# Eight-expert feed-forward network: two matmuls with biases and a ReLU

A Trainium2 kernel in Tile, and a series of changes to it. Each change is traced through the code, then its result is given.

Each of eight experts computes relu(x·w1 + b1)·w2 + b2 from fp16 operands accumulated as fp32 in PSUM. Vector transposes `x` into `xT` and `b1` into `b1T`. PE runs a loop of `E + LAG` passes, doing the first layer of expert s in the `ph` banks and the second layer of expert s − 3 in the `po` banks. Scalar applies bias and ReLU into `hT` and evicts token block 0, Vector evicts token block 1, GpSimd issues the weight loads and grouped stores, and SP turns landed loads into units of `s_go` for PE. Nearly all of this lies in one hand-synchronised section ordered by `s_xT`, `s_ph`, `s_credit`, `s_po`, `s_out`, `s_go` and `s_last`.

## The reference

~~~python
import numpy as np
def setup_inputs():
    n_experts, capacity, hidden, expert_hidden = 8, 256, 512, 2048
    return {
        "x": np.random.randn(n_experts, capacity, hidden).astype(np.float32),
        "w1": np.random.randn(n_experts, hidden, expert_hidden).astype(np.float32),
        "w2": np.random.randn(n_experts, expert_hidden, hidden).astype(np.float32),
        "b1": np.random.randn(n_experts, expert_hidden).astype(np.float32),
        "b2": np.random.randn(n_experts, hidden).astype(np.float32),
    }
def reference(x: np.ndarray, w1: np.ndarray, w2: np.ndarray,
              b1: np.ndarray, b2: np.ndarray) -> np.ndarray:
    h = np.matmul(x, w1) + b1[:, np.newaxis, :]
    h = np.maximum(h, 0)
    return (np.matmul(h, w2) + b2[:, np.newaxis, :]).astype(np.float32)
import numpy as _np_drawn
_drawn = setup_inputs
def setup_inputs():
    _np_drawn.random.seed(5911908)
    return _drawn()
~~~

## The kernel

This version passes the check below.

~~~python
from contextlib import ExitStack
import concourse.bass as bass
import concourse.tile as tile
from concourse import bass_utils, mybir
from concourse._compat import with_exitstack
@with_exitstack
def kernel_body(
    ctx: ExitStack,
    tc: tile.TileContext,
    x: bass.AP,
    w1: bass.AP,
    w2: bass.AP,
    b1: bass.AP,
    b2: bass.AP,
    out: bass.AP,
):
    nc = tc.nc
    fp32 = mybir.dt.float32
    fp16 = mybir.dt.float16
    relu = mybir.ActivationFunctionType.Relu
    PE = mybir.EngineType.PE
    E, T, H = x.shape
    M = w1.shape[2]
    P = 128
    nTB = T // P
    nKC = H // P
    nJ = M // P
    half = nJ // 2
    FIRST = 12
    B = 32
    nB = P // B
    LAG = 3
    NW = 3
    NPH = 4
    GROUPS = {0: 4, 4: 2}
    HALVED = (E - 2, E - 1)
    X_LOADS = {2: 2, 4: 4}
    group_of = {first + i: (first, n) for first, n in GROUPS.items() for i in range(n)}
    def sbuf(name, shape, dtype):
        return ctx.enter_context(nc.sbuf_tensor(name, shape, dtype))
    def sem(name):
        return ctx.enter_context(nc.semaphore(name=name))
    ones1 = sbuf("ones1", [1, P], fp16)
    warm = sbuf("warm", [1, P], fp16)
    b2_sb = sbuf("b2_sb", [1, (LAG + E) * H], fp16)
    b1_rows = sbuf("b1_rows", [E * nB, M // nB], fp32)
    b1T = sbuf("b1T", [P, nJ * B + nB - 1], fp32)
    w1_sb = sbuf("w1_sb", [P, NW * nKC * M], fp16)
    w2_sb = sbuf("w2_sb", [P, NW * nJ * H], fp16)
    xT = sbuf("xT", [P, 2 * nKC * T], fp16)
    hT = sbuf("hT", [P, (LAG + 1) * nJ * T], fp16)
    x32 = [sbuf(f"x32_{e}", [P, nTB, H], fp32) for e in range(2)]
    x16 = {}
    for e in range(2):
        x16[e] = (sbuf(f"x_{e}", [P, nTB, H], fp16), 0, nTB)
    x_group = {}
    for first, n in X_LOADS.items():
        R = n * T // P
        x_group[first] = sbuf(f"x_{first}", [P, R, H], fp16)
        for i in range(n):
            x16[first + i] = (x_group[first], i * (P // n), R)
    results = {}
    for first, n in GROUPS.items():
        t = sbuf(f"out_{first}", [P, n * nTB, H], fp32)
        for i in range(n):
            results[first + i] = t
    results[E - 2], results[E - 1] = x32
    ph = ctx.enter_context(nc.psum_tensor("ph", [P, NPH, H], fp32))
    po = ctx.enter_context(nc.psum_tensor("po", [P, 2 * nTB * H], fp32))
    landed = {}
    def load(engine, key, **kw):
        landed[key] = sem(f"d_{key}")
        engine.dma_start(**kw).then_inc(landed[key], 16)
    s_b1 = sem("b1T")
    s_xT = sem("xT")
    s_ph = sem("ph")
    s_credit = sem("ph_free")
    s_po = sem("po")
    s_out = [sem(f"out{tb}") for tb in range(nTB)]
    s_go = sem("weights")
    s_last = sem("last_stores")
    nc.vector.sem_inc(s_last, 16 * len(HALVED))
    def transposes(e):
        t, p0, R = x16[e]
        n = R // nTB
        if e >= 2:
            first = max(f for f in X_LOADS if f <= e)
            nc.vector.wait_ge(landed[f"x{first}"], 16)
            nc.vector.wait_ge(s_ph, nJ * (e - 1))
        mine = xT[:, e % 2 * nKC * T : (e % 2 + 1) * nKC * T].rearrange("p (kc t) -> p kc t", kc=nKC)
        last = None
        for g in range(T // R // B):
            src = t[p0 + B * g : p0 + B * (g + 1)]
            for b in range(nB):
                block = src[:, :, b * (H // nB) : (b + 1) * (H // nB)].rearrange(
                    "p (n tb) (i kc) -> p tb kc n i", tb=nTB, kc=nKC)
                dst = mine[b * B : (b + 1) * B].rearrange(
                    "p kc (tb g i n) -> p tb g kc n i", tb=nTB, i=B, n=n)
                if n == 1:
                    last = nc.vector.transpose(out=dst[:, :, g, :, 0, :], in_=block[:, :, :, 0, :])
                    continue
                for tb in range(nTB):
                    last = nc.vector.transpose(out=dst[:, tb, g], in_=block[:, tb])
        return last
    nc.vector.memset(ones1[:], 1.0)
    tc.keep_in_program_order(nc.scalar.activation(out=warm[:], in_=ones1[:], func=relu))
    tc.keep_in_program_order(nc.scalar.dma_start(
        out=b1_rows[:], in_=b1.rearrange("e (b i) -> (e b) i", b=nB)))
    for e in range(2):
        nc.sync.dma_start(out=x32[e][:], in_=x[e].rearrange("(p tb) h -> p tb h", tb=nTB))
    nc.vector.tensor_copy(out=x16[0][0][:], in_=x32[0][:])
    transposes(0)
    tc.keep_in_program_order(nc.scalar.copy(out=x16[1][0][:], in_=x32[1][:]))
    section = ctx.enter_context(ExitStack())
    by_hand = section.enter_context(tc.tile_critical(
        sync_engine=mybir.EngineType.SP, no_gpsimd_drain=True))
    def load_x(first):
        n = X_LOADS[first]
        R = n * T // P
        load(nc.gpsimd, f"x{first}", out=x_group[first][:],
             in_=x[first : first + n].rearrange("e (p r) h -> (e p) r h", r=R))
    def load_w1(e):
        if e >= NW:
            nc.gpsimd.wait_ge(s_ph, nJ * (e - NW + 1))
        at = e % NW * nKC * M
        load(nc.gpsimd, f"w1_{e}",
             out=w1_sb[:, at : at + nKC * M].rearrange("p (kc m) -> p kc m", kc=nKC),
             in_=w1[e].rearrange("(p kc) m -> p kc m", kc=nKC))
    def load_w2(e):
        if e >= NW:
            nc.gpsimd.wait_ge(s_po, nTB * (e - NW + 1))
        dst = w2_sb[:, e % NW * nJ * H : (e % NW + 1) * nJ * H].rearrange("p (j h) -> p j h", j=nJ)
        src = w2[e].rearrange("(p j) h -> p j h", j=nJ)
        cuts = (0, FIRST, nJ) if e in HALVED else (0, nJ)
        for lo, hi in zip(cuts, cuts[1:]):
            load(nc.gpsimd, f"w2_{e}_{lo}", out=dst[:, lo:hi], in_=src[:, lo:hi])
    def flush(first):
        n = GROUPS[first]
        for tb in range(nTB):
            nc.gpsimd.wait_ge(s_out[tb], first + n)
        load(nc.gpsimd, f"out{first}", in_=results[first][:],
             out=out[first : first + n].rearrange("e (p r) h -> (e p) r h", r=n * nTB))
    load_w1(0)
    load(nc.gpsimd, "b2", out=b2_sb[:, LAG * H :],
         in_=b2.rearrange("e h -> (e h)").rearrange("(o f) -> o f", o=1))
    for s in range(1, E + LAG - 1):
        if s < E:
            if s in X_LOADS:
                load_x(s)
            load_w1(s)
        if s >= LAG:
            load_w2(s - LAG)
    load_w2(E - 1)
    tc.wait_critical_data_deps()
    for first in GROUPS:
        flush(first)
    nc.vector.sem_inc(s_last, -16 * len(HALVED))
    nc.vector.sem_inc(s_xT, 1)
    for b in range(nB):
        turned = nc.vector.transpose(
            out=b1T[b * B : (b + 1) * B, nB - 1 - b : nB - 1 - b + nJ * B],
            in_=b1_rows[:].rearrange("r (i j) -> r j i", j=nJ),
        )
    turned.then_inc(s_b1, 1)
    def evict(e, tb):
        engine = nc.vector if tb else nc.scalar
        copy = nc.vector.tensor_copy if tb else nc.scalar.copy
        first, n = group_of.get(e, (e, 1))
        rows = P // n
        at = (e - first) * rows
        engine.wait_ge(s_po, nTB * e + tb + 1)
        for k in range(n):
            bank = (e % 2 * nTB + tb) * H
            last = copy(out=results[e][at : at + rows, k * nTB + tb, :],
                        in_=po[k * rows : (k + 1) * rows, bank : bank + H])
        last.then_inc(s_out[tb], 1)
    for s in range(E + LAG):
        if s + 1 < E:
            transposes(s + 1).then_inc(s_xT, 1)
        if s >= LAG:
            evict(s - LAG, 1)
    nc.scalar.wait_ge(s_b1, 1)
    for s in range(E + LAG):
        if s < E:
            split = group_of.get(s, (s, 1))[1]
            if s > LAG:
                nc.scalar.wait_ge(s_po, nTB * (s - LAG))
            for j in range(nJ):
                mine = hT[:, s % (LAG + 1) * nJ * T : (s % (LAG + 1) + 1) * nJ * T]
                bias_at = j * B + s * nB + nB - 1
                nc.scalar.wait_ge(s_ph, nJ * s + j + 1)
                nc.scalar.activation(
                    out=mine.rearrange("p (tb j k i) -> p j tb k i", tb=nTB, j=nJ, k=split)[:, j],
                    in_=ph[:, j % NPH, 0:T].rearrange("p (tb i k) -> p tb k i", tb=nTB, k=split),
                    func=relu,
                    bias=b1T[:, bias_at : bias_at + 1],
                    scale=1.0,
                ).then_inc(s_credit, 1)
        if s >= LAG:
            evict(s - LAG, 0)
    for first in GROUPS:
        nc.scalar.wait_ge(landed[f"out{first}"], 16)
    def go(key, n=1):
        nc.sync.wait_ge(landed[key], 16)
        nc.sync.sem_inc(s_go, n)
    def store(e, p0, p1, engine):
        dst = out[e].rearrange("(p r) h -> p r h", r=nTB)
        engine.dma_start(out=dst[p0:p1], in_=results[e][p0:p1]).then_inc(s_last, 16)
    for s in range(E + LAG):
        if s == 0:
            nc.sync.wait_ge(landed["b2"], 16)
        if s < E:
            nc.sync.wait_ge(s_xT, s + 1)
            go(f"w1_{s}")
        e = s - LAG
        if e >= 2:
            for tb in range(nTB):
                nc.sync.wait_ge(s_out[tb], e - 1)
        if e >= 0 and e not in HALVED:
            go(f"w2_{e}_0", 2 * nTB)
        elif e == E - 2:
            go(f"w2_{e}_0")
            go(f"w2_{e}_{FIRST}", 2 * nTB - 1)
        elif e == E - 1:
            go(f"w2_{e}_0")
            for tb in range(nTB):
                nc.sync.wait_ge(s_out[tb], e)
            store(E - 2, 0, P, nc.sync)
            go(f"w2_{e}_{FIRST}", 2 * nTB - 1)
    for tb in range(nTB):
        nc.sync.wait_ge(s_out[tb], E)
    store(E - 1, 0, P, nc.sync)
    nc.tensor.sem_inc(s_credit, NPH)
    def take(s, n=1):
        nc.tensor.wait_ge(s, n).then_inc(s, -n)
    def at(value, most):
        return nc.tensor.snap(value.with_bounds(min_val=0, max_val=most))
    with nc.Fori(0, E + LAG, 1, engines=[PE]) as s:
        nc.tensor.wait_ge(s_credit, NPH)
        w_at = at(s % NW * (nKC * M), (NW - 1) * nKC * M)
        with nc.tensor.If(s < E):
            x_at = at(s % 2 * (nKC * T), nKC * T)
            take(s_go)
            with nc.Fori(w_at, w_at + nJ, half, engines=[PE]) as w_from:
                w_from = w_from.with_bounds(min_val=0, max_val=(NW - 1) * nKC * M + half)
                for j in range(half):
                    for kc in range(nKC):
                        last = nc.tensor.matmul(
                            ph[:, j % NPH, 0:T],
                            w1_sb[:, bass.ds(w_from + (kc * M + j), P, nJ)],
                            xT[:, bass.ds(x_at + kc * T, T)],
                            start=(kc == 0),
                            stop=(kc == nKC - 1),
                        )
                        if kc == 0:
                            last.wait_op(s_credit, j + 1, "sem-ge")
                    last.then_inc(s_ph, 1)
                nc.tensor.sem_inc(s_credit, -half)
        with nc.tensor.If(s >= LAG):
            t_at = at((s + 1) % (LAG + 1) * (nTB * H), LAG * nTB * H)
            with nc.Fori(t_at, t_at + nTB * H, H, engines=[PE]) as t:
                t = t.with_bounds(min_val=0, max_val=((LAG + 1) * nTB - 1) * H)
                nc.tensor.wait_ge(s_go, 1)
                bank = po[:, bass.ds((t % (2 * nTB * H)).with_bounds(min_val=0, max_val=(2 * nTB - 1) * H), H)]
                nc.tensor.matmul(bank, ones1[:], b2_sb[:, bass.ds(s * H, H)],
                                 start=True, stop=False)
                for j in range(nJ):
                    if j == FIRST:
                        nc.tensor.wait_ge(s_go, 2)
                    last = nc.tensor.matmul(
                        bank,
                        hT[:, bass.ds(t * (nJ * P // H) + j * P, P)],
                        w2_sb[:, bass.ds(w_at + j * H, H)],
                        start=False,
                        stop=(j == nJ - 1),
                    )
                last.then_inc(s_po, 1)
                nc.tensor.sem_inc(s_go, -2)
    section.close()
    landing = nc.sync.nop().wait_op(s_last, 16 * len(HALVED), "sem-ge")
    tc.add_manual_dep(landing.ins, by_hand.name, mybir.DependencyInfo(
        mybir.DependencyClass.NoSync, mybir.DependencyReason.DATA), reason="behind the section")
_INS = ['x', 'w1', 'w2', 'b1', 'b2']
_OUTS = [((8, 256, 512), 'float32')]
def kernel(**inputs):
    import numpy as _np
    import concourse.bacc as _bacc
    import concourse.tile as _tile
    from concourse import mybir as _mybir
    from concourse.bass_utils import run_bass_kernel_spmd as _run
    nc = _bacc.Bacc("TRN2", target_bir_lowering=False, num_devices=1)
    arrays, args = {}, []
    for name in _INS:
        a = _np.ascontiguousarray(inputs[name])
        if a.dtype.kind in "iu":
            a = a.astype(_np.int64)
        arrays[f"in_{name}_dram"] = a
        args.append(nc.dram_tensor(f"in_{name}_dram", a.shape, _mybir.dt.from_np(a.dtype), kind="ExternalInput").ap())
    for i, (shape, dtype) in enumerate(_OUTS):
        dt = _mybir.dt.from_np(_np.dtype(dtype))
        args.append(nc.dram_tensor(f"out_{i}_dram", shape, dt, kind="ExternalOutput").ap())
    with _tile.TileContext(nc) as tc:
        kernel_body(tc, *args)
    r = _run(nc, [arrays], core_ids=[0])
    got = tuple(r.results[0][f"out_{i}_dram"] for i in range(len(_OUTS)))
    return got[0]
~~~

## The check

Each version is built for the chip and then run in the instruction-level simulator with its race detector on. The run must end, and the outputs must be finite and agree with the reference within bounds. A version can fail by a data race (a PSUM bank conflict among them), a semaphore race, a deadlock, NaN or inf, wrong values, a read of memory that it has not written, or a refusal by the build. The simulator fills memory that was never written with NaN and refuses most reads of bytes that still belong to an earlier tile. Tile gives a tile its slot at its first write; tiles of one tag take their slots in the order in which the code first writes them, while other ready work may be reordered; a deadlock over slots is found when the kernel is built.

## Change 1, to the kernel above

~~~diff
--- before.py
+++ after.py
@@ -34,7 +34,7 @@
     NPH = 4
     GROUPS = {0: 4, 4: 2}
     HALVED = (E - 2, E - 1)
-    X_LOADS = {2: 2, 4: 4}
+    X_LOADS = {2: 4, 6: 2}
     group_of = {first + i: (first, n) for first, n in GROUPS.items() for i in range(n)}
     def sbuf(name, shape, dtype):
         return ctx.enter_context(nc.sbuf_tensor(name, shape, dtype))
@@ -43,8 +43,8 @@
     ones1 = sbuf("ones1", [1, P], fp16)
     warm = sbuf("warm", [1, P], fp16)
     b2_sb = sbuf("b2_sb", [1, (LAG + E) * H], fp16)
-    b1_rows = sbuf("b1_rows", [E * nB, M // nB], fp32)
-    b1T = sbuf("b1T", [P, nJ * B + nB - 1], fp32)
+    b1_rows = sbuf("b1_rows", [P, M // nB], fp32)
+    b1T = sbuf("b1T", [P, nJ * B], fp32)
     w1_sb = sbuf("w1_sb", [P, NW * nKC * M], fp16)
     w2_sb = sbuf("w2_sb", [P, NW * nJ * H], fp16)
     xT = sbuf("xT", [P, 2 * nKC * T], fp16)
@@ -80,6 +80,18 @@
     s_go = sem("weights")
     s_last = sem("last_stores")
     nc.vector.sem_inc(s_last, 16 * len(HALVED))
+    def rows_of(e):
+        return x16[e][2] // nTB, group_of.get(e, (e, 1))[1]
+    def by_row(e):
+        n, m = rows_of(e)
+        return n == 1 or m == 1 or n == m
+    def columns(e, ap):
+        n, m = rows_of(e)
+        if by_row(e) and n == m:
+            return ap.rearrange("p (k tb i) -> p tb k i", tb=nTB, k=m)
+        if by_row(e) and n > 1:
+            return ap.rearrange("p (n tb i) -> p tb i n", tb=nTB, n=n)
+        return ap.rearrange("p (tb i k) -> p tb k i", tb=nTB, k=m)
     def transposes(e):
         t, p0, R = x16[e]
         n = R // nTB
@@ -92,20 +104,23 @@
         for g in range(T // R // B):
             src = t[p0 + B * g : p0 + B * (g + 1)]
             for b in range(nB):
-                block = src[:, :, b * (H // nB) : (b + 1) * (H // nB)].rearrange(
-                    "p (n tb) (i kc) -> p tb kc n i", tb=nTB, kc=nKC)
-                dst = mine[b * B : (b + 1) * B].rearrange(
-                    "p kc (tb g i n) -> p tb g kc n i", tb=nTB, i=B, n=n)
-                if n == 1:
-                    last = nc.vector.transpose(out=dst[:, :, g, :, 0, :], in_=block[:, :, :, 0, :])
+                block = src[:, :, b * (H // nB) : (b + 1) * (H // nB)]
+                dst = mine[b * B : (b + 1) * B]
+                if by_row(e):
+                    last = nc.vector.transpose(
+                        out=dst.rearrange("p kc (r g i) -> p g kc r i", r=R, i=B)[:, g],
+                        in_=block.rearrange("p r (i kc) -> p kc r i", kc=nKC))
                     continue
                 for tb in range(nTB):
-                    last = nc.vector.transpose(out=dst[:, tb, g], in_=block[:, tb])
+                    last = nc.vector.transpose(
+                        out=dst.rearrange("p kc (tb g i n) -> p tb g kc n i", tb=nTB, i=B, n=n)[:, tb, g],
+                        in_=block.rearrange("p (n tb) (i kc) -> p tb kc n i", tb=nTB, kc=nKC)[:, tb])
         return last
     nc.vector.memset(ones1[:], 1.0)
     tc.keep_in_program_order(nc.scalar.activation(out=warm[:], in_=ones1[:], func=relu))
     tc.keep_in_program_order(nc.scalar.dma_start(
-        out=b1_rows[:], in_=b1.rearrange("e (b i) -> (e b) i", b=nB)))
+        out=b1_rows[:].rearrange("(b r) i -> b r i", b=nB)[:, 0:E],
+        in_=b1.rearrange("e (b i) -> b e i", b=nB)))
     for e in range(2):
         nc.sync.dma_start(out=x32[e][:], in_=x[e].rearrange("(p tb) h -> p tb h", tb=nTB))
     nc.vector.tensor_copy(out=x16[0][0][:], in_=x32[0][:])
@@ -156,12 +171,8 @@
         flush(first)
     nc.vector.sem_inc(s_last, -16 * len(HALVED))
     nc.vector.sem_inc(s_xT, 1)
-    for b in range(nB):
-        turned = nc.vector.transpose(
-            out=b1T[b * B : (b + 1) * B, nB - 1 - b : nB - 1 - b + nJ * B],
-            in_=b1_rows[:].rearrange("r (i j) -> r j i", j=nJ),
-        )
-    turned.then_inc(s_b1, 1)
+    nc.vector.transpose(
+        out=b1T[:], in_=b1_rows[:].rearrange("r (i j) -> r j i", j=nJ)).then_inc(s_b1, 1)
     def evict(e, tb):
         engine = nc.vector if tb else nc.scalar
         copy = nc.vector.tensor_copy if tb else nc.scalar.copy
@@ -182,16 +193,16 @@
     nc.scalar.wait_ge(s_b1, 1)
     for s in range(E + LAG):
         if s < E:
-            split = group_of.get(s, (s, 1))[1]
             if s > LAG:
                 nc.scalar.wait_ge(s_po, nTB * (s - LAG))
             for j in range(nJ):
                 mine = hT[:, s % (LAG + 1) * nJ * T : (s % (LAG + 1) + 1) * nJ * T]
-                bias_at = j * B + s * nB + nB - 1
+                bias_at = j * B + s
                 nc.scalar.wait_ge(s_ph, nJ * s + j + 1)
+                view = columns(s, ph[:, j % NPH, 0:T])
                 nc.scalar.activation(
-                    out=mine.rearrange("p (tb j k i) -> p j tb k i", tb=nTB, j=nJ, k=split)[:, j],
-                    in_=ph[:, j % NPH, 0:T].rearrange("p (tb i k) -> p tb k i", tb=nTB, k=split),
+                    out=mine.rearrange("p (tb j k i) -> p j tb k i", tb=nTB, j=nJ, k=view.shape[2])[:, j],
+                    in_=view,
                     func=relu,
                     bias=b1T[:, bias_at : bias_at + 1],
                     scale=1.0,
~~~

The change regroups the `x` loads, selects token order through `columns`, and replaces four bias transposes with one over a 128-partition `b1_rows`. Two things are to be checked: whether the DMA and transpose put each expert's bias at column `j * B + s` of `b1T` using only written rows of `b1_rows`, and whether `columns` gives `hT` the token order that `evict` and the stores assume.

`b1_rows` is an SBUF tensor of shape `[P, M // nB]`, so its first axis is the 128 partitions. The DMA's `out` applies `rearrange("(b r) i -> b r i", b=nB)` and `[:, 0:E]`, which splits that axis into b = 4 and r = 32. The Trainium skill, page "SBUF — State Buffer", says that an operand takes its partitions from dim 0 alone. Here dim 1 would step partitions too. Every other SBUF rearrange in the kernel keeps its partition axis whole; this view cannot be formed, and the build stops on it.

The intended transpose would put `b1[s, 16 * (32b + i) + j]` at row 32b + i, column `j * B + s`, which is right. It would also read rows 8 to 31 of each block, which no line writes. That second fault needs the transpose to run, so the build refusal is met first.

For `columns`, experts 2 and 3 read column (2k + tb)·32 + i as token 8i + 2k + tb, and 6 and 7 read (2n + tb)·64 + i as 4i + 2n + tb. The rest use token 2q + tb in column 128tb + q. All agree with `evict`.

Verdict: the build refuses it.

Result: the version was refused by the build.

~~~text
AssertionError: Cannot rearrange SBTensorHandle or PSumTensorHandle across different partitions
  line 314, in kernel: kernel_body(tc, *args)
  line 122, in kernel_body: out=b1_rows[:].rearrange("(b r) i -> b r i", b=nB)[:, 0:E],
~~~

## Change 2, to the kernel above

~~~diff
--- before.py
+++ after.py
@@ -34,7 +34,7 @@
     NPH = 4
     GROUPS = {0: 4, 4: 2}
     HALVED = (E - 2, E - 1)
-    X_LOADS = {2: 2, 4: 4}
+    X_LOADS = {2: 4, 6: 2}
     group_of = {first + i: (first, n) for first, n in GROUPS.items() for i in range(n)}
     def sbuf(name, shape, dtype):
         return ctx.enter_context(nc.sbuf_tensor(name, shape, dtype))
@@ -80,6 +80,18 @@
     s_go = sem("weights")
     s_last = sem("last_stores")
     nc.vector.sem_inc(s_last, 16 * len(HALVED))
+    def rows_of(e):
+        return x16[e][2] // nTB, group_of.get(e, (e, 1))[1]
+    def by_row(e):
+        n, m = rows_of(e)
+        return n == 1 or m == 1 or n == m
+    def columns(e, ap):
+        n, m = rows_of(e)
+        if by_row(e) and n == m:
+            return ap.rearrange("p (k tb i) -> p tb k i", tb=nTB, k=m)
+        if by_row(e) and n > 1:
+            return ap.rearrange("p (n tb i) -> p tb i n", tb=nTB, n=n)
+        return ap.rearrange("p (tb i k) -> p tb k i", tb=nTB, k=m)
     def transposes(e):
         t, p0, R = x16[e]
         n = R // nTB
@@ -92,15 +104,17 @@
         for g in range(T // R // B):
             src = t[p0 + B * g : p0 + B * (g + 1)]
             for b in range(nB):
-                block = src[:, :, b * (H // nB) : (b + 1) * (H // nB)].rearrange(
-                    "p (n tb) (i kc) -> p tb kc n i", tb=nTB, kc=nKC)
-                dst = mine[b * B : (b + 1) * B].rearrange(
-                    "p kc (tb g i n) -> p tb g kc n i", tb=nTB, i=B, n=n)
-                if n == 1:
-                    last = nc.vector.transpose(out=dst[:, :, g, :, 0, :], in_=block[:, :, :, 0, :])
+                block = src[:, :, b * (H // nB) : (b + 1) * (H // nB)]
+                dst = mine[b * B : (b + 1) * B]
+                if by_row(e):
+                    last = nc.vector.transpose(
+                        out=dst.rearrange("p kc (r g i) -> p g kc r i", r=R, i=B)[:, g],
+                        in_=block.rearrange("p r (i kc) -> p kc r i", kc=nKC))
                     continue
                 for tb in range(nTB):
-                    last = nc.vector.transpose(out=dst[:, tb, g], in_=block[:, tb])
+                    last = nc.vector.transpose(
+                        out=dst.rearrange("p kc (tb g i n) -> p tb g kc n i", tb=nTB, i=B, n=n)[:, tb, g],
+                        in_=block.rearrange("p (n tb) (i kc) -> p tb kc n i", tb=nTB, kc=nKC)[:, tb])
         return last
     nc.vector.memset(ones1[:], 1.0)
     tc.keep_in_program_order(nc.scalar.activation(out=warm[:], in_=ones1[:], func=relu))
@@ -163,8 +177,9 @@
         )
     turned.then_inc(s_b1, 1)
     def evict(e, tb):
-        engine = nc.vector if tb else nc.scalar
-        copy = nc.vector.tensor_copy if tb else nc.scalar.copy
+        by_vector = tb == 1 and e < E - LAG
+        engine = nc.vector if by_vector else nc.scalar
+        copy = nc.vector.tensor_copy if by_vector else nc.scalar.copy
         first, n = group_of.get(e, (e, 1))
         rows = P // n
         at = (e - first) * rows
@@ -174,7 +189,7 @@
             last = copy(out=results[e][at : at + rows, k * nTB + tb, :],
                         in_=po[k * rows : (k + 1) * rows, bank : bank + H])
         last.then_inc(s_out[tb], 1)
-    for s in range(E + LAG):
+    for s in range(E):
         if s + 1 < E:
             transposes(s + 1).then_inc(s_xT, 1)
         if s >= LAG:
@@ -182,22 +197,24 @@
     nc.scalar.wait_ge(s_b1, 1)
     for s in range(E + LAG):
         if s < E:
-            split = group_of.get(s, (s, 1))[1]
             if s > LAG:
                 nc.scalar.wait_ge(s_po, nTB * (s - LAG))
             for j in range(nJ):
                 mine = hT[:, s % (LAG + 1) * nJ * T : (s % (LAG + 1) + 1) * nJ * T]
                 bias_at = j * B + s * nB + nB - 1
                 nc.scalar.wait_ge(s_ph, nJ * s + j + 1)
+                view = columns(s, ph[:, j % NPH, 0:T])
                 nc.scalar.activation(
-                    out=mine.rearrange("p (tb j k i) -> p j tb k i", tb=nTB, j=nJ, k=split)[:, j],
-                    in_=ph[:, j % NPH, 0:T].rearrange("p (tb i k) -> p tb k i", tb=nTB, k=split),
+                    out=mine.rearrange("p (tb j k i) -> p j tb k i", tb=nTB, j=nJ, k=view.shape[2])[:, j],
+                    in_=view,
                     func=relu,
                     bias=b1T[:, bias_at : bias_at + 1],
                     scale=1.0,
                 ).then_inc(s_credit, 1)
         if s >= LAG:
             evict(s - LAG, 0)
+        if s >= E:
+            evict(s - LAG, 1)
     for first in GROUPS:
         nc.scalar.wait_ge(landed[f"out{first}"], 16)
     def go(key, n=1):
~~~

The change regroups the `x` loads, adds `columns` for token order, and moves the last `LAG` experts' `tb == 1` evictions from Vector to Scalar. Two things are to be checked: whether `columns` matches the column order that `transposes` writes for every expert, and whether each wait on `s_out[1]` identifies the finished evictions when Vector and Scalar both increment it.

`rows_of` gives (n, m) = (1, 4) for experts 0 and 1, (4, 4) for 2 and 3, (4, 2) for 4 and 5, and (2, 1) for 6 and 7. By rows, `transposes` puts token pR + r in column r·T/R + p, with R = 2n. The n = m view reads column (2k + tb)·32 + i as token 8i + 2k + tb, and the (2, 1) view reads (2n + tb)·64 + i as 4i + 2n + tb. The others hold token 2q + tb in column 128tb + q. `columns` matches `evict`.

Vector adds to `s_out[1]` for experts 0 to 4 and Scalar for 5 to 7. At e = 6, SP's `nc.sync.wait_ge(s_out[tb], e - 1)` asks for 5, meaning that expert 4 has left its banks. Scalar's `evict(5, 1)` needs only `s_po` at 12, which follows from SP's pass e = 5, where 4 sufficed.

Nothing orders that increment after Vector's `evict(4, 1)` or after SP's wait for 5. Scalar may supply the fifth count while Vector still copies expert 4's bank, which expert 6 then overwrites.

Verdict: it fails with a semaphore race.

Result: the version failed with a semaphore race.

~~~text
SemaphoreRace: Activation (I-505) increments semaphore 106:out1 from 5 to 6 and is not ordered after SP (I-564)'s wait for it >= 5, which can be met by DVE (I-215) (incremented it to 5) and also by this update: on hardware the wait may pass after either.
~~~

## Change 3, to the kernel above

~~~diff
--- before.py
+++ after.py
@@ -26,7 +26,7 @@
     nKC = H // P
     nJ = M // P
     half = nJ // 2
-    FIRST = 12
+    TURN = half - 1
     B = 32
     nB = P // B
     LAG = 3
@@ -80,6 +80,7 @@
     s_go = sem("weights")
     s_last = sem("last_stores")
     nc.vector.sem_inc(s_last, 16 * len(HALVED))
+    s_first = sem("first_loads")
     def transposes(e):
         t, p0, R = x16[e]
         n = R // nTB
@@ -103,14 +104,20 @@
                     last = nc.vector.transpose(out=dst[:, tb, g], in_=block[:, tb])
         return last
     nc.vector.memset(ones1[:], 1.0)
-    tc.keep_in_program_order(nc.scalar.activation(out=warm[:], in_=ones1[:], func=relu))
+    tc.keep_in_program_order(nc.scalar.activation(out=warm[:], in_=ones1[:], func=relu).then_inc(s_first, 1))
     tc.keep_in_program_order(nc.scalar.dma_start(
         out=b1_rows[:], in_=b1.rearrange("e (b i) -> (e b) i", b=nB)))
     for e in range(2):
         nc.sync.dma_start(out=x32[e][:], in_=x[e].rearrange("(p tb) h -> p tb h", tb=nTB))
-    nc.vector.tensor_copy(out=x16[0][0][:], in_=x32[0][:])
-    transposes(0)
-    tc.keep_in_program_order(nc.scalar.copy(out=x16[1][0][:], in_=x32[1][:]))
+    for e in range(2):
+        nc.vector.tensor_copy(out=x16[e][0][:], in_=x32[e][:])
+        if e == 0:
+            transposes(e)
+    for b in range(nB):
+        nc.vector.transpose(
+            out=b1T[b * B : (b + 1) * B, nB - 1 - b : nB - 1 - b + nJ * B],
+            in_=b1_rows[:].rearrange("r (i j) -> r j i", j=nJ),
+        )
     section = ctx.enter_context(ExitStack())
     by_hand = section.enter_context(tc.tile_critical(
         sync_engine=mybir.EngineType.SP, no_gpsimd_drain=True))
@@ -131,15 +138,16 @@
             nc.gpsimd.wait_ge(s_po, nTB * (e - NW + 1))
         dst = w2_sb[:, e % NW * nJ * H : (e % NW + 1) * nJ * H].rearrange("p (j h) -> p j h", j=nJ)
         src = w2[e].rearrange("(p j) h -> p j h", j=nJ)
-        cuts = (0, FIRST, nJ) if e in HALVED else (0, nJ)
-        for lo, hi in zip(cuts, cuts[1:]):
-            load(nc.gpsimd, f"w2_{e}_{lo}", out=dst[:, lo:hi], in_=src[:, lo:hi])
+        size = half if e in HALVED else nJ
+        for lo in range(0, nJ, size):
+            load(nc.gpsimd, f"w2_{e}_{lo}", out=dst[:, lo : lo + size], in_=src[:, lo : lo + size])
     def flush(first):
         n = GROUPS[first]
         for tb in range(nTB):
             nc.gpsimd.wait_ge(s_out[tb], first + n)
         load(nc.gpsimd, f"out{first}", in_=results[first][:],
              out=out[first : first + n].rearrange("e (p r) h -> (e p) r h", r=n * nTB))
+    nc.gpsimd.wait_ge(s_first, 1)
     load_w1(0)
     load(nc.gpsimd, "b2", out=b2_sb[:, LAG * H :],
          in_=b2.rearrange("e h -> (e h)").rearrange("(o f) -> o f", o=1))
@@ -217,16 +225,16 @@
             for tb in range(nTB):
                 nc.sync.wait_ge(s_out[tb], e - 1)
         if e >= 0 and e not in HALVED:
-            go(f"w2_{e}_0", 2 * nTB)
+            go(f"w2_{e}_0", 2)
         elif e == E - 2:
             go(f"w2_{e}_0")
-            go(f"w2_{e}_{FIRST}", 2 * nTB - 1)
+            go(f"w2_{e}_{half}")
         elif e == E - 1:
             go(f"w2_{e}_0")
             for tb in range(nTB):
                 nc.sync.wait_ge(s_out[tb], e)
             store(E - 2, 0, P, nc.sync)
-            go(f"w2_{e}_{FIRST}", 2 * nTB - 1)
+            go(f"w2_{e}_{half}")
     for tb in range(nTB):
         nc.sync.wait_ge(s_out[tb], E)
     store(E - 1, 0, P, nc.sync)
@@ -257,27 +265,34 @@
                     last.then_inc(s_ph, 1)
                 nc.tensor.sem_inc(s_credit, -half)
         with nc.tensor.If(s >= LAG):
-            t_at = at((s + 1) % (LAG + 1) * (nTB * H), LAG * nTB * H)
-            with nc.Fori(t_at, t_at + nTB * H, H, engines=[PE]) as t:
-                t = t.with_bounds(min_val=0, max_val=((LAG + 1) * nTB - 1) * H)
+            h_at = at((s + 1) % (LAG + 1) * (nJ * T), LAG * nJ * T)
+            bank_at = at((s + 1) % 2 * (nTB * H), nTB * H)
+            banks = [po[:, bass.ds(bank_at + tb * H, H)] for tb in range(nTB)]
+            def second(tb, h_from, w2_from, j, stop=False):
+                return nc.tensor.matmul(
+                    banks[tb],
+                    hT[:, bass.ds(h_from + (tb * nJ + j) * P, P)],
+                    w2_sb[:, bass.ds(w2_from + j * H, H)],
+                    start=False,
+                    stop=stop,
+                )
+            nc.tensor.wait_ge(s_go, 1)
+            for tb in range(nTB):
+                nc.tensor.matmul(banks[tb], ones1[:], b2_sb[:, bass.ds(s * H, H)], start=True, stop=False)
+            with nc.Fori(h_at, h_at + 2 * TURN * P, TURN * P, engines=[PE]) as h_from:
+                h_from = h_from.with_bounds(min_val=0, max_val=LAG * nJ * T + TURN * P)
+                w2_from = at((h_from - h_at) * (H // P) + w_at, ((NW - 1) * nJ + TURN) * H)
                 nc.tensor.wait_ge(s_go, 1)
-                bank = po[:, bass.ds((t % (2 * nTB * H)).with_bounds(min_val=0, max_val=(2 * nTB - 1) * H), H)]
-                nc.tensor.matmul(bank, ones1[:], b2_sb[:, bass.ds(s * H, H)],
-                                 start=True, stop=False)
-                for j in range(nJ):
-                    if j == FIRST:
-                        nc.tensor.wait_ge(s_go, 2)
-                    last = nc.tensor.matmul(
-                        bank,
-                        hT[:, bass.ds(t * (nJ * P // H) + j * P, P)],
-                        w2_sb[:, bass.ds(w_at + j * H, H)],
-                        start=False,
-                        stop=(j == nJ - 1),
-                    )
+                for tb in range(nTB):
+                    for j in range(TURN):
+                        second(tb, h_from, w2_from, j)
+                nc.tensor.sem_inc(s_go, -1)
+            for tb in range(nTB):
+                for j in range(2 * TURN, nJ):
+                    last = second(tb, h_at, w_at, j, stop=(j == nJ - 1))
                 last.then_inc(s_po, 1)
-                nc.tensor.sem_inc(s_go, -2)
     section.close()
-    landing = nc.sync.nop().wait_op(s_last, 16 * len(HALVED), "sem-ge")
+    landing = nc.scalar.sem_inc(s_first, 1).wait_op(s_last, 16 * len(HALVED), "sem-ge")
     tc.add_manual_dep(landing.ins, by_hand.name, mybir.DependencyInfo(
         mybir.DependencyClass.NoSync, mybir.DependencyReason.DATA), reason="behind the section")
 _INS = ['x', 'w1', 'w2', 'b1', 'b2']
~~~

The change interleaves both token blocks of the second matmul in turns of `TURN`, makes the first weight load wait on `s_first`, and moves the final wait to Scalar. Two things are to be checked: whether the `s_go` counts cover every `w2_sb` slice and `po` bank before use, and whether the closing `s_last` wait runs behind the section and covers both last stores.

SP adds one `s_go` unit per w1 load and two per expert of w2; for `HALVED` experts the first follows blocks 0 to 7 and the second blocks 8 to 15. PE takes one unit per first layer and one per turn, so both sides count 8 + 16 = 24, in the same order. Turn 0 reads j 0 to 6; turn 1 reads 7 to 13, and 14 and 15 follow the second unit. From e = 2, SP waits for `s_out[tb]` at e − 1 on both blocks before the first w2 unit, and the bias matmuls wait for that unit. The Trainium skill, page "PSUM — Partial Sum Buffer", says that a starting matmul clears only its own bank and matmuls complete in order, so the two open groups coexist and each `s_po` count is exact.

`s_last` starts at 32. Vector subtracts 32 ahead of the section's transposes that raise `s_b1`, which Scalar awaits. `add_manual_dep` keeps the Scalar `sem_inc` behind `by_hand`. Afterwards only two stores add, 16 each, so 32 requires both.

Verdict: it passes the check.

Result: the version passed the check.

## Change 4, to the kernel above

~~~diff
--- before.py
+++ after.py
@@ -34,7 +34,7 @@
     NPH = 4
     GROUPS = {0: 4, 4: 2}
     HALVED = (E - 2, E - 1)
-    X_LOADS = {2: 2, 4: 4}
+    X_LOADS = {2: 4, 6: 2}
     group_of = {first + i: (first, n) for first, n in GROUPS.items() for i in range(n)}
     def sbuf(name, shape, dtype):
         return ctx.enter_context(nc.sbuf_tensor(name, shape, dtype))
@@ -76,10 +76,23 @@
     s_ph = sem("ph")
     s_credit = sem("ph_free")
     s_po = sem("po")
+    s_tail = sem("out_tail")
     s_out = [sem(f"out{tb}") for tb in range(nTB)]
     s_go = sem("weights")
     s_last = sem("last_stores")
     nc.vector.sem_inc(s_last, 16 * len(HALVED))
+    def rows_of(e):
+        return x16[e][2] // nTB, group_of.get(e, (e, 1))[1]
+    def by_row(e):
+        n, m = rows_of(e)
+        return n == 1 or m == 1 or n == m
+    def columns(e, ap):
+        n, m = rows_of(e)
+        if by_row(e) and n == m:
+            return ap.rearrange("p (k tb i) -> p tb k i", tb=nTB, k=m)
+        if by_row(e) and n > 1:
+            return ap.rearrange("p (n tb i) -> p tb i n", tb=nTB, n=n)
+        return ap.rearrange("p (tb i k) -> p tb k i", tb=nTB, k=m)
     def transposes(e):
         t, p0, R = x16[e]
         n = R // nTB
@@ -92,15 +105,17 @@
         for g in range(T // R // B):
             src = t[p0 + B * g : p0 + B * (g + 1)]
             for b in range(nB):
-                block = src[:, :, b * (H // nB) : (b + 1) * (H // nB)].rearrange(
-                    "p (n tb) (i kc) -> p tb kc n i", tb=nTB, kc=nKC)
-                dst = mine[b * B : (b + 1) * B].rearrange(
-                    "p kc (tb g i n) -> p tb g kc n i", tb=nTB, i=B, n=n)
-                if n == 1:
-                    last = nc.vector.transpose(out=dst[:, :, g, :, 0, :], in_=block[:, :, :, 0, :])
+                block = src[:, :, b * (H // nB) : (b + 1) * (H // nB)]
+                dst = mine[b * B : (b + 1) * B]
+                if by_row(e):
+                    last = nc.vector.transpose(
+                        out=dst.rearrange("p kc (r g i) -> p g kc r i", r=R, i=B)[:, g],
+                        in_=block.rearrange("p r (i kc) -> p kc r i", kc=nKC))
                     continue
                 for tb in range(nTB):
-                    last = nc.vector.transpose(out=dst[:, tb, g], in_=block[:, tb])
+                    last = nc.vector.transpose(
+                        out=dst.rearrange("p kc (tb g i n) -> p tb g kc n i", tb=nTB, i=B, n=n)[:, tb, g],
+                        in_=block.rearrange("p (n tb) (i kc) -> p tb kc n i", tb=nTB, kc=nKC)[:, tb])
         return last
     nc.vector.memset(ones1[:], 1.0)
     tc.keep_in_program_order(nc.scalar.activation(out=warm[:], in_=ones1[:], func=relu))
@@ -114,6 +129,26 @@
     section = ctx.enter_context(ExitStack())
     by_hand = section.enter_context(tc.tile_critical(
         sync_engine=mybir.EngineType.SP, no_gpsimd_drain=True))
+    def evict(e, tb):
+        by_vector = tb == 1 and e < E - LAG
+        engine = nc.vector if by_vector else nc.scalar
+        copy = nc.vector.tensor_copy if by_vector else nc.scalar.copy
+        first, n = group_of.get(e, (e, 1))
+        rows = P // n
+        at = (e - first) * rows
+        engine.wait_ge(s_po, nTB * e + tb + 1)
+        for k in range(n):
+            bank = (e % 2 * nTB + tb) * H
+            last = copy(out=results[e][at : at + rows, k * nTB + tb, :],
+                        in_=po[k * rows : (k + 1) * rows, bank : bank + H])
+        last.then_inc(s_tail if tb and not by_vector else s_out[tb], 1)
+    def wait_out(engine, n):
+        for tb in range(nTB):
+            if n <= E - LAG:
+                engine.wait_ge(s_out[tb], n)
+        if n > E - LAG:
+            engine.wait_ge(s_out[1], E - LAG)
+            engine.wait_ge(s_tail, n - (E - LAG))
     def load_x(first):
         n = X_LOADS[first]
         R = n * T // P
@@ -136,8 +171,7 @@
             load(nc.gpsimd, f"w2_{e}_{lo}", out=dst[:, lo:hi], in_=src[:, lo:hi])
     def flush(first):
         n = GROUPS[first]
-        for tb in range(nTB):
-            nc.gpsimd.wait_ge(s_out[tb], first + n)
+        wait_out(nc.gpsimd, first + n)
         load(nc.gpsimd, f"out{first}", in_=results[first][:],
              out=out[first : first + n].rearrange("e (p r) h -> (e p) r h", r=n * nTB))
     load_w1(0)
@@ -162,19 +196,7 @@
             in_=b1_rows[:].rearrange("r (i j) -> r j i", j=nJ),
         )
     turned.then_inc(s_b1, 1)
-    def evict(e, tb):
-        engine = nc.vector if tb else nc.scalar
-        copy = nc.vector.tensor_copy if tb else nc.scalar.copy
-        first, n = group_of.get(e, (e, 1))
-        rows = P // n
-        at = (e - first) * rows
-        engine.wait_ge(s_po, nTB * e + tb + 1)
-        for k in range(n):
-            bank = (e % 2 * nTB + tb) * H
-            last = copy(out=results[e][at : at + rows, k * nTB + tb, :],
-                        in_=po[k * rows : (k + 1) * rows, bank : bank + H])
-        last.then_inc(s_out[tb], 1)
-    for s in range(E + LAG):
+    for s in range(E):
         if s + 1 < E:
             transposes(s + 1).then_inc(s_xT, 1)
         if s >= LAG:
@@ -182,22 +204,24 @@
     nc.scalar.wait_ge(s_b1, 1)
     for s in range(E + LAG):
         if s < E:
-            split = group_of.get(s, (s, 1))[1]
             if s > LAG:
                 nc.scalar.wait_ge(s_po, nTB * (s - LAG))
             for j in range(nJ):
                 mine = hT[:, s % (LAG + 1) * nJ * T : (s % (LAG + 1) + 1) * nJ * T]
                 bias_at = j * B + s * nB + nB - 1
                 nc.scalar.wait_ge(s_ph, nJ * s + j + 1)
+                view = columns(s, ph[:, j % NPH, 0:T])
                 nc.scalar.activation(
-                    out=mine.rearrange("p (tb j k i) -> p j tb k i", tb=nTB, j=nJ, k=split)[:, j],
-                    in_=ph[:, j % NPH, 0:T].rearrange("p (tb i k) -> p tb k i", tb=nTB, k=split),
+                    out=mine.rearrange("p (tb j k i) -> p j tb k i", tb=nTB, j=nJ, k=view.shape[2])[:, j],
+                    in_=view,
                     func=relu,
                     bias=b1T[:, bias_at : bias_at + 1],
                     scale=1.0,
                 ).then_inc(s_credit, 1)
         if s >= LAG:
             evict(s - LAG, 0)
+        if s >= E:
+            evict(s - LAG, 1)
     for first in GROUPS:
         nc.scalar.wait_ge(landed[f"out{first}"], 16)
     def go(key, n=1):
@@ -223,12 +247,10 @@
             go(f"w2_{e}_{FIRST}", 2 * nTB - 1)
         elif e == E - 1:
             go(f"w2_{e}_0")
-            for tb in range(nTB):
-                nc.sync.wait_ge(s_out[tb], e)
+            wait_out(nc.sync, e)
             store(E - 2, 0, P, nc.sync)
             go(f"w2_{e}_{FIRST}", 2 * nTB - 1)
-    for tb in range(nTB):
-        nc.sync.wait_ge(s_out[tb], E)
+    wait_out(nc.sync, E)
     store(E - 1, 0, P, nc.sync)
     nc.tensor.sem_inc(s_credit, NPH)
     def take(s, n=1):
~~~

The change regroups the `x` loads, adds `columns`, moves late `tb == 1` evictions to Scalar, and counts those on `s_tail` through `wait_out`. Two things are to be checked: whether every wait on `s_out[1]`, including the `e - 1` wait in the sync loop, asks for a count that semaphore reaches, and whether `wait_out` covers both token blocks once `n` exceeds `E - LAG`.

`by_vector` requires e < `E - LAG` = 5, so `s_out[1]` is raised by Vector for experts 0 to 4 and ends at 5. Block 1 of experts 5 to 7 counts on `s_tail`. `flush` and both store waits go through `wait_out`, but the sync loop keeps `nc.sync.wait_ge(s_out[tb], e - 1)` for both blocks. At e = 6 it asks `s_out[1]` for 5, which arrives. At e = 7 it asks for 6, one above the last value that semaphore takes.

For n above 5, `wait_out` asks `s_out[1]` for 5 and `s_tail` for n − 5. Scalar issues `evict(e, 0)` before `evict(e, 1)`, and the Trainium skill, page "PSUM — Partial Sum Buffer", gives ScalarE a strict FIFO queue. A count on `s_tail` therefore covers block 0 too, and this place holds.

At e = 7 SP stops before `go(f"w2_{e}_0")`. PE, in pass s = 10, waits for one unit of `s_go`, which is 0. `s_po` stays at 14, and Scalar's `evict(7, 0)` needs 15. Vector has no eviction left to raise `s_out[1]`, so SP never moves.

Verdict: it deadlocks.

Result: the version deadlocked.

~~~text
DeadlockException: Deadlock detected!
simulate(): machine quiescent with 7 timeline(s) still parked — deadlock:
  The program has branches, so an instruction said to be still to come may never run.
  Core 0: SP is stuck at I-570 (EventSemaphore, just before kernel.py:232): out1 (Sem107) is 5 and must be >= 6. Everything found on this core that adds to it has run; DVE I-215 (TensorCopy, kernel.py:142) is the last in program order.
  Core 0: PE is stuck at I-1221 (FusedRegOps, just before kernel.py:287): weights (Sem108) is 0 and must be >= 1. SP I-570 (EventSemaphore, just before kernel.py:232) would add 1, but SP is stuck at it; 1 more instruction would add to it; PE I-669 (EventSemaphore, just after kernel.py:292) has lowered it.
[cut]
~~~

## Change 5, on top of change 3

~~~diff
--- before.py
+++ after.py
@@ -108,16 +108,11 @@
     tc.keep_in_program_order(nc.scalar.dma_start(
         out=b1_rows[:], in_=b1.rearrange("e (b i) -> (e b) i", b=nB)))
     for e in range(2):
-        nc.sync.dma_start(out=x32[e][:], in_=x[e].rearrange("(p tb) h -> p tb h", tb=nTB))
-    for e in range(2):
-        nc.vector.tensor_copy(out=x16[e][0][:], in_=x32[e][:])
-        if e == 0:
-            transposes(e)
-    for b in range(nB):
-        nc.vector.transpose(
-            out=b1T[b * B : (b + 1) * B, nB - 1 - b : nB - 1 - b + nJ * B],
-            in_=b1_rows[:].rearrange("r (i j) -> r j i", j=nJ),
-        )
+        tc.keep_in_program_order(nc.sync.dma_start(
+            out=x32[e][:], in_=x[e].rearrange("(p tb) h -> p tb h", tb=nTB)))
+    nc.vector.tensor_copy(out=x16[0][0][:], in_=x32[0][:])
+    transposes(0)
+    tc.keep_in_program_order(nc.scalar.copy(out=x16[1][0][:], in_=x32[1][:]))
     section = ctx.enter_context(ExitStack())
     by_hand = section.enter_context(tc.tile_critical(
         sync_engine=mybir.EngineType.SP, no_gpsimd_drain=True))
@@ -138,9 +133,9 @@
             nc.gpsimd.wait_ge(s_po, nTB * (e - NW + 1))
         dst = w2_sb[:, e % NW * nJ * H : (e % NW + 1) * nJ * H].rearrange("p (j h) -> p j h", j=nJ)
         src = w2[e].rearrange("(p j) h -> p j h", j=nJ)
-        size = half if e in HALVED else nJ
-        for lo in range(0, nJ, size):
-            load(nc.gpsimd, f"w2_{e}_{lo}", out=dst[:, lo : lo + size], in_=src[:, lo : lo + size])
+        cuts = (0, half, nJ) if e in HALVED else (0, nJ)
+        for lo, hi in zip(cuts, cuts[1:]):
+            load(nc.gpsimd, f"w2_{e}_{lo}", out=dst[:, lo:hi], in_=src[:, lo:hi])
     def flush(first):
         n = GROUPS[first]
         for tb in range(nTB):
~~~

The change pins the two `x32` loads in program order, returns the `x16[1]` copy to Scalar, drops the `b1T` transposes ahead of the section, and respells the `w2` cuts. Two things are to be checked: whether the section's `transposes(1)` is ordered after the Scalar copy into `x16[1]`, and whether the remaining transposes fill `b1T` from landed `b1_rows` before `s_b1` releases Scalar.

The Scalar copy into `x16[1][0]` is written ahead of `by_hand`, outside the section, and reads `x32[1]`, which SP loads there. Inside the section Vector's first loop trip calls `transposes(1)`, whose own waits are skipped because `if e >= 2` is false. What orders it is the section's own wait for earlier work, which Vector makes before its first line of the section; the first kernel, which passes, relies on that wait for this same Scalar copy and for the DMA into `b1_rows`. Scalar's copy needs only SP's load, and the warm activation that releases GpSimd through `s_first` precedes that copy, so no circle forms. The cuts (0, 8) and (8, 16) keep the keys that `go` names.

Four b1 transposes remain in the section, behind the same wait, so the DMA into `b1_rows` has landed. Transpose b writes rows 32b to 32b + 31 and columns 3 − b to 514 − b of `b1T`. Scalar reads `bias_at = j * B + s * nB + nB - 1`, between 3 and 511, inside every range; it selects source row 4s + b, which is expert s. Vector's queue is strict FIFO, and `turned` is the fourth transpose, so `s_b1` at 1 covers all four.

Verdict: it passes the check.

Result: the version passed the check.
